# Half-unit loading and splitting of the first two weight units, with the gain transpose moved to the front of the start-up

A Trainium2 kernel in raw Bass, reviewed for correctness before it was run.

## The reference

~~~python
import jax
import jax.numpy as jnp
from jax import lax
import numpy as np
D_MODEL = 1024
BATCH = 1
SEQ = 512
DEPTH = 2
N_A_LAYERS = DEPTH // 2
N_B_LAYERS = DEPTH - N_A_LAYERS
A_HEADS = 8
A_HEAD_DIM = D_MODEL // A_HEADS
MOBA_BLOCK = 256
MOBA_TOPK = 3
MOBA_Q_CHUNK = 64
B_HEADS = 8
QK_NOPE_DIM = 128
QK_ROPE_DIM = 64
V_HEAD_DIM = D_MODEL // B_HEADS
Q_LORA_RANK = D_MODEL // 2
KV_LORA_RANK = D_MODEL // 4
MLA_Q_BLOCK = 128
D_FF = ((8 * D_MODEL // 3 + 255) // 256) * 256
ROPE_THETA = 10000.0
NORM_EPS = 1e-6
N_SUBLAYER_NORMS = 6
kernel_name = "yoco_moba_mla_macaron_sandwich"
def rms_norm(x, g):
    xf = x.astype(jnp.float32)
    y = xf * lax.rsqrt(jnp.mean(xf * xf, axis=-1, keepdims=True) + NORM_EPS)
    return (y * g.astype(jnp.float32)).astype(x.dtype)
def rope_tables(seq_len, dim):
    inv_freq = 1.0 / (ROPE_THETA ** (jnp.arange(0, dim, 2, dtype=jnp.float32) / dim))
    ang = jnp.arange(seq_len, dtype=jnp.float32)[:, None] * inv_freq[None, :]
    return jnp.cos(ang), jnp.sin(ang)
def apply_rope(x, cos, sin):
    half = x.shape[-1] // 2
    xf = x.astype(jnp.float32)
    x1, x2 = xf[..., :half], xf[..., half:]
    return jnp.concatenate([x1 * cos - x2 * sin, x1 * sin + x2 * cos], axis=-1).astype(x.dtype)
def swiglu(h, w1, w3, w2):
    return (jax.nn.silu(h @ w1) * (h @ w3)) @ w2
def moba_attention(q, k, v):
    bsz, nh, s_len, dh = q.shape
    nb = -(-s_len // MOBA_BLOCK)
    pad = nb * MOBA_BLOCK - s_len
    k_blk = jnp.pad(k, ((0, 0), (0, 0), (0, pad), (0, 0))).reshape(bsz, nh, nb, MOBA_BLOCK, dh)
    v_blk = jnp.pad(v, ((0, 0), (0, 0), (0, pad), (0, 0))).reshape(bsz, nh, nb, MOBA_BLOCK, dh)
    k_mean = jnp.mean(k_blk.astype(jnp.float32), axis=3)
    k_sel = min(MOBA_TOPK, nb - 1)
    scale = dh ** -0.5
    key_off = jnp.arange(MOBA_BLOCK)
    n_chunks = s_len // MOBA_Q_CHUNK
    gather = jax.vmap(jax.vmap(lambda blocks, idx: blocks[idx]))
    def chunk(c):
        start = c * MOBA_Q_CHUNK
        qc = lax.dynamic_slice_in_dim(q, start, MOBA_Q_CHUNK, axis=2)
        qpos = start + jnp.arange(MOBA_Q_CHUNK)
        own = start // MOBA_BLOCK
        logits = []
        top_i = None
        if k_sel > 0:
            gate = jnp.einsum('bhqd,bhnd->bhqn', qc.astype(jnp.float32), k_mean)
            gate = jnp.where(jnp.arange(nb) < own, gate, -jnp.inf)
            _, top_i = lax.top_k(gate, k_sel)
            valid = jnp.arange(k_sel) < own
            for s in range(k_sel):
                kg = gather(k_blk, top_i[..., s])
                l = jnp.einsum('bhqd,bhqkd->bhqk', qc, kg).astype(jnp.float32) * scale
                logits.append(jnp.where(valid[s], l, -jnp.inf))
        k_own = lax.dynamic_index_in_dim(k_blk, own, axis=2, keepdims=False)
        v_own = lax.dynamic_index_in_dim(v_blk, own, axis=2, keepdims=False)
        l_own = jnp.einsum('bhqd,bhkd->bhqk', qc, k_own).astype(jnp.float32) * scale
        causal = (own * MOBA_BLOCK + key_off)[None, :] <= qpos[:, None]
        logits.append(jnp.where(causal, l_own, -jnp.inf))
        p = jax.nn.softmax(jnp.concatenate(logits, axis=-1), axis=-1).astype(v.dtype)
        out = jnp.einsum('bhqk,bhkd->bhqd', p[..., k_sel * MOBA_BLOCK:], v_own)
        for s in range(k_sel):
            vg = gather(v_blk, top_i[..., s])
            out = out + jnp.einsum('bhqk,bhqkd->bhqd', p[..., s * MOBA_BLOCK:(s + 1) * MOBA_BLOCK], vg)
        return out
    outs = lax.map(chunk, jnp.arange(n_chunks))
    return outs.transpose(1, 2, 0, 3, 4).reshape(bsz, nh, s_len, dh)
def moba_mixer(h, w_qkv, w_o, cos_h, sin_h):
    bsz, s_len, _ = h.shape
    qkv = (h @ w_qkv).reshape(bsz, s_len, 3, A_HEADS, A_HEAD_DIM)
    q = apply_rope(qkv[:, :, 0], cos_h, sin_h).transpose(0, 2, 1, 3)
    k = apply_rope(qkv[:, :, 1], cos_h, sin_h).transpose(0, 2, 1, 3)
    v = qkv[:, :, 2].transpose(0, 2, 1, 3)
    o = moba_attention(q, k, v)
    return o.transpose(0, 2, 1, 3).reshape(bsz, s_len, A_HEADS * A_HEAD_DIM) @ w_o
def mla_shared_kv(h, kv_in_norm, w_dkv_kr, kv_norm, w_ukv, cos_r, sin_r):
    bsz, s_len, _ = h.shape
    ckr = rms_norm(h, kv_in_norm) @ w_dkv_kr
    c_kv = rms_norm(ckr[..., :KV_LORA_RANK], kv_norm)
    k_rope = apply_rope(ckr[..., KV_LORA_RANK:], cos_r, sin_r)
    kv = (c_kv @ w_ukv).reshape(bsz, s_len, B_HEADS, QK_NOPE_DIM + V_HEAD_DIM)
    return kv[..., :QK_NOPE_DIM], k_rope, kv[..., QK_NOPE_DIM:]
def mla_mixer(h, w_dq, q_norm, w_uq, w_o, k_nope, k_rope, v, cos_rh, sin_rh):
    bsz, s_len, _ = h.shape
    cq = rms_norm(h @ w_dq, q_norm)
    q = (cq @ w_uq).reshape(bsz, s_len, B_HEADS, QK_NOPE_DIM + QK_ROPE_DIM)
    q_nope = q[..., :QK_NOPE_DIM]
    q_rope = apply_rope(q[..., QK_NOPE_DIM:], cos_rh, sin_rh)
    scale = (QK_NOPE_DIM + QK_ROPE_DIM) ** -0.5
    kpos = jnp.arange(s_len)
    def block(i):
        s0 = i * MLA_Q_BLOCK
        qn = lax.dynamic_slice_in_dim(q_nope, s0, MLA_Q_BLOCK, axis=1)
        qr = lax.dynamic_slice_in_dim(q_rope, s0, MLA_Q_BLOCK, axis=1)
        logits = (jnp.einsum('bqhd,bkhd->bhqk', qn, k_nope)
                  + jnp.einsum('bqhd,bkd->bhqk', qr, k_rope)).astype(jnp.float32) * scale
        qpos = s0 + jnp.arange(MLA_Q_BLOCK)
        logits = jnp.where(kpos[None, :] <= qpos[:, None], logits, -jnp.inf)
        p = jax.nn.softmax(logits, axis=-1).astype(v.dtype)
        return jnp.einsum('bhqk,bkhd->bqhd', p, v)
    o = lax.map(block, jnp.arange(s_len // MLA_Q_BLOCK))
    o = o.transpose(1, 0, 2, 3, 4).reshape(bsz, s_len, B_HEADS * V_HEAD_DIM)
    return o @ w_o
def setup_inputs(seed: int = 0) -> dict:
    key = jax.random.key(seed)
    ks = jax.random.split(key, 20)
    def w(k, shape, fan_in):
        return jax.random.normal(k, shape, jnp.float32) * fan_in ** -0.5
    def gain(k, shape):
        return 1.0 + 0.02 * jax.random.normal(k, shape, jnp.float32)
    return {
        'x': jax.random.normal(ks[0], (BATCH, SEQ, D_MODEL), jnp.float32),
        'norm_gains': gain(ks[1], (DEPTH, N_SUBLAYER_NORMS, D_MODEL)),
        'ffn_w1': w(ks[2], (DEPTH, 2, D_MODEL, D_FF), D_MODEL),
        'ffn_w3': w(ks[3], (DEPTH, 2, D_MODEL, D_FF), D_MODEL),
        'ffn_w2': w(ks[4], (DEPTH, 2, D_FF, D_MODEL), D_FF),
        'moba_w_qkv': w(ks[5], (N_A_LAYERS, D_MODEL, 3 * A_HEADS * A_HEAD_DIM), D_MODEL),
        'moba_w_o': w(ks[6], (N_A_LAYERS, A_HEADS * A_HEAD_DIM, D_MODEL), A_HEADS * A_HEAD_DIM),
        'mla_w_dq': w(ks[7], (N_B_LAYERS, D_MODEL, Q_LORA_RANK), D_MODEL),
        'mla_q_norm': gain(ks[8], (N_B_LAYERS, Q_LORA_RANK)),
        'mla_w_uq': w(ks[9], (N_B_LAYERS, Q_LORA_RANK, B_HEADS * (QK_NOPE_DIM + QK_ROPE_DIM)), Q_LORA_RANK),
        'mla_w_o': w(ks[10], (N_B_LAYERS, B_HEADS * V_HEAD_DIM, D_MODEL), B_HEADS * V_HEAD_DIM),
        'kv_in_norm': gain(ks[11], (D_MODEL,)),
        'w_dkv_kr': w(ks[12], (D_MODEL, KV_LORA_RANK + QK_ROPE_DIM), D_MODEL),
        'kv_norm': gain(ks[13], (KV_LORA_RANK,)),
        'w_ukv': w(ks[14], (KV_LORA_RANK, B_HEADS * (QK_NOPE_DIM + V_HEAD_DIM)), KV_LORA_RANK),
    }
def reference(x, norm_gains, ffn_w1, ffn_w3, ffn_w2, moba_w_qkv, moba_w_o, mla_w_dq, mla_q_norm,
              mla_w_uq, mla_w_o, kv_in_norm, w_dkv_kr, kv_norm, w_ukv):
    s_len = x.shape[1]
    cos_a, sin_a = rope_tables(s_len, A_HEAD_DIM)
    cos_r, sin_r = rope_tables(s_len, QK_ROPE_DIM)
    k_nope = k_rope = v_sh = None
    for l in range(DEPTH):
        g = norm_gains[l]
        x = x + 0.5 * rms_norm(swiglu(rms_norm(x, g[0]), ffn_w1[l, 0], ffn_w3[l, 0], ffn_w2[l, 0]), g[1])
        hn = rms_norm(x, g[2])
        if l < N_A_LAYERS:
            mix = moba_mixer(hn, moba_w_qkv[l], moba_w_o[l], cos_a[:, None, :], sin_a[:, None, :])
        else:
            j = l - N_A_LAYERS
            mix = mla_mixer(hn, mla_w_dq[j], mla_q_norm[j], mla_w_uq[j], mla_w_o[j],
                            k_nope, k_rope, v_sh, cos_r[:, None, :], sin_r[:, None, :])
        x = x + rms_norm(mix, g[3])
        x = x + 0.5 * rms_norm(swiglu(rms_norm(x, g[4]), ffn_w1[l, 1], ffn_w3[l, 1], ffn_w2[l, 1]), g[5])
        if l == N_A_LAYERS - 1:
            k_nope, k_rope, v_sh = mla_shared_kv(x, kv_in_norm, w_dkv_kr, kv_norm, w_ukv, cos_r, sin_r)
    return x
_drawn_inputs = setup_inputs
def setup_inputs(seed=0):
    import zlib
    import numpy as np
    out = dict(_drawn_inputs(seed))
    spreads = {}
    factors = {'mla_q_norm': 8.0, 'kv_in_norm': 5.434, 'kv_norm': 5.03}
    for name, (base, spread) in spreads.items():
        noise = np.random.default_rng([zlib.crc32(name.encode()), seed]).standard_normal(out[name].shape)
        drawn = base * np.exp(spread * noise) if base else spread * noise
        out[name] = jnp.asarray(drawn.astype(out[name].dtype))
    for name, factor in factors.items():
        out[name] = (out[name] * factor).astype(out[name].dtype)
    return out
~~~

## The kernel before

This version passed the check below.

Parts that the change does not touch are left out, as marked.

~~~python
from contextlib import ExitStack
import concourse.bass as bass
from concourse import mybir
ALU = mybir.AluOpType
ACT = mybir.ActivationFunctionType
F32 = mybir.dt.float32
F32R = mybir.dt.float32r
AX_X = mybir.AxisListType.X
P = 128
SLOTS = 4
UT = 8
NEG = -3.0e38
def yoco_kernel(nc: bass.Bass, x, norm_gains, ffn_w1, ffn_w3, ffn_w2, moba_w_qkv, moba_w_o, mla_w_dq,
                mla_q_norm, mla_w_uq, mla_w_o, kv_in_norm, w_dkv_kr, kv_norm, w_ukv,
                rope_a, rope_r, out):
    _, S, D = x.shape
    L, _, _, FF = ffn_w1.shape
    KD = D // P
    KF = FF // P
    TS = S // P
    HEADS = moba_w_o.shape[1] // P
    QR = mla_w_dq.shape[2]
    KQ = QR // P
    KVR = kv_norm.shape[0]
    KK = KVR // P
    ROPE = w_dkv_kr.shape[1] - KVR
    HQ = P + ROPE
    RH = ROPE // 2
    A_SCALE = float(P) ** -0.5
    B_SCALE = float(HQ) ** -0.5
    EPS = 1e-6
    DOWN = [min(UT, KF - s) for s in range(0, KF, UT)]
    ND = len(DOWN)
    assert KD == UT and KF == 22 and ND == 3 and TS == 4 and HEADS == 8 and ROPE == 64 and KQ == 4 and KK == 2
    FS, KH = 6, KD // 2
    FAST = KF - FS
    FFN_U = [(UT, 1)] * (2 * FS) + [(UT, 1), (UT, 1), (UT + KH, 0), (0, 0)] * FAST + [(n, 1) for n in DOWN] * KD
    MOBA_U = [(UT, 1)] * (3 * HEADS + KD)
    KV_U = [(UT, 1)] * KK + [(UT // 2, 4)] * 2
    MLA_U = [(UT, 1)] * KQ + [(KQ, 4), (UT, 3), (UT, 3)] * (HEADS // 2) + [(UT, 1)] * KD
    stages = [FFN_U, MOBA_U, FFN_U, [], FFN_U[:SLOTS] + KV_U + FFN_U[SLOTS:], MLA_U, FFN_U]
    KV_ST = 4
    KV_U0 = sum(len(s) for s in stages[:KV_ST]) + SLOTS
    TAIL_FFN, TAIL_WO = (KD - 2, KD - 1), (KD - 4, KD - 3, KD - 2, KD - 1)
    FFN_R, WO_R = 2 * FS + KD + len(TAIL_FFN), KD + len(TAIL_WO)
    results = [FFN_R, 3 * HEADS + WO_R, FFN_R, 0, FFN_R + KK + 1, KQ + 7 * (HEADS // 2) + WO_R, FFN_R]
    units = [u for s in stages for u in s]
    NU = len(units)
    U0 = [sum(len(s) for s in stages[:i]) for i in range(len(stages))]
    R0 = [sum(results[:i]) for i in range(len(stages))]
    assert all(u % SLOTS == 0 for u in U0)
    FFN_STAGE = {0: 0, 2: 1, 4: 2, 6: 3}
    def tile_unit(u, f):
        return u + 2 * FS + 4 * (f - FS)
    def down_unit(u):
        return tile_unit(u, KF)
    raw_slot = {u: u % SLOTS for u in range(NU)}
    for st in FFN_STAGE:
        for f in range(FS, KF):
            w = tile_unit(U0[st] + (len(KV_U) if st == KV_ST else 0), f)
            raw_slot.update({w: 2 * (f % 2), w + 1: 2 * (f % 2) + 1})
    landed, in_slot = [], [0] * SLOTS
    for u, (_, dmas) in enumerate(units):
# ... lines 64 to 66 left out
    POST_FFN, POST_WO = (N_F0, N_F1, N_F2, N_F3), (N_MOBA, N_MLA)
    TAIL = [TAIL_FFN if n in POST_FFN else TAIL_WO if n in POST_WO else () for n in range(14)]
    LAST = [len(tail) for tail in TAIL]
    SQUARES, ADDS = [4] * 14, [6] * 14
# ... lines 71 to 81 left out
    HALF = S // 2
    HT = TS // 2
# ... lines 84 to 86 left out
    GROUPS, OUT_GROUPS = ((0, 2), (2, 5), (5, KD)), tuple((k, k + 2) for k in range(0, KD, 2))
# ... lines 88 to 91 left out
    G_KVIN = L * 6 * KD
    G_Q = G_KVIN + KD
    G_KV = G_Q + KQ
    NG = G_KV + KK
    with ExitStack() as ctx:
# ... lines 97 to 123 left out
        T = [sb(f"tmp{i}", [P, S]) for i in range(4)]
# ... lines 125 to 157 left out
        HID = ((0, 3), (3, 6), (6, 10), (10, 14), (14, 18), (18, 21), (21, 22))
# ... lines 159 to 171 left out
        POFF = [P * c * (c + 1) // 2 for c in range(TS + 1)]
        prob = over("prob", [P, POFF[TS]])
        TOFF = [sum((TS - i) * P for i in range(j)) + P * (j == TS - 1) for j in range(TS)]
# ... lines 175 to 186 left out
        BANK = [(0, 2 * P), (0, 0), (1, 0), (2, 0)]
        PIECES = [(0,), (1,), (2, 3)]
        acc = [ctx.enter_context(nc.psum_tensor(f"acc{i}", [P, S], F32)) for i in range(4)]
        duo = [ctx.enter_context(nc.psum_tensor(f"duo{i}", [P, 2 * S], F32)) for i in range(2)]
# ... lines 191 to 202 left out
            if n in POST_FFN:
                return ((acc[2], acc[3]), (sco[1], sco[2]))[e]
            return ((acc[2], acc[3], acc[0], acc[1]), (sco[1], sco[2], acc[2], acc[3]))[e]
        def last_square(n, i):
            return (T[1], T[2], T[0], Rb)[i]
        att_banks, att_free = {}, {}
        for st, special in ((1, {6: aux}), (5, {KQ: sco[1], KQ + 1: sco[2]})):
            att_banks[st] = [special.get(rr, acc[rr if rr < 4 else rr % 2]) for rr in range(results[st] - WO_R)]
            att_free[st] = [max([i + 1 for i in range(rr) if att_banks[st][i] is b], default=0)
                            for rr, b in enumerate(att_banks[st])]
        wo_bank = (acc[0], acc[1], sco[1], sco[2])
        def sem(name):
            return ctx.enter_context(nc.semaphore(name))
        raw_full = [sem(f"raw_full{i}") for i in range(SLOTS)]
        w_hi = sem("w_hi")
        w_lo = sem("w_lo")
        unit_done = sem("unit_done")
        head_psum = sem("head_psum")
        half_psum = sem("half_psum")
        evacuated = sem("evacuated")
        const_ready = sem("const_ready")
        gains_in = sem("gains_in")
        gains_psum = sem("gains_psum")
        gains_ready = sem("gains_ready")
        x_in = [sem(f"x_in{c}") for c in range(TS)]
        x_psum = sem("x_psum")
        x_copied = sem("x_copied")
        x_ready = sem("x_ready")
        xhi_ready = sem("xhi_ready")
        xg_ready = sem("xg_ready")
        y_ready = sem("y_ready")
# ... lines 234 to 331 left out
        def _(sp):
            def slot_free(u):
                if isinstance(u, int) and u < SLOTS:
                    return
                sp.wait_ge(w_lo, u - SLOTS + 1)
            def load(slot, j, src):
                n, w = src.shape[1], src.shape[2]
                sp.dma_start(raw[:, slot, j:j + n, 0:w], src).then_inc(raw_full[slot], 16)
            def rope_columns(even, odd):
                return ((0, even), (RH, odd), (2 * RH, even + RH), (3 * RH, odd + RH))
            def kpn(w):
                return w.rearrange("(k p) n -> p k n", p=P)
            def ffn(st, layer, i):
                w1, w3 = kpn(ffn_w1[layer, i]), kpn(ffn_w3[layer, i])
                w2 = kpn(ffn_w2[layer, i])
                def up(f, j, free):
                    for a, w in enumerate((w1, w3)):
                        free(a)
                        load(2 * j + a, 0, w[:, :, bass.ds(f * P, P)])
                if st == 0:
                    for e in range(2):
                        load_x(e)
                        for a, w in enumerate((w1, w3)):
                            load(2 * e + a, 0, w[:, :, e * P:(e + 1) * P])
                else:
                    for f in range(2):
                        up(f, f, lambda a: slot_free(U0[st] + 2 * f + a))
                u0 = U0[st]
                if st == KV_ST:
                    shared_kv()
                    u0 += len(KV_U)
                for f in range(2, FS + 2):
                    up(f, f % 2, lambda a: slot_free(u0 + 2 * f + a))
                def read(w):
                    sp.wait_ge(w_lo, w + 2)
                with sp.Fori(FS // 2 + 1, KF // 2) as it:
                    for j in range(2):
                        up(2 * it + j, j, lambda a: read(tile_unit(u0, 2 * it + j - 2)))
                d0 = down_unit(u0)
# ... lines 371 to 382 left out
            def shared_kv():
                dkv = kpn(w_dkv_kr)
                plain(KV_U0, dkv, range(0, KVR, P))
                for part in range(2):
                    u = KV_U0 + KK + part
                    slot_free(u)
                    for c, src in rope_columns(KVR, KVR):
                        sp.dma_start(raw[:, u % SLOTS, 0:UT // 2, c:c + RH],
                                     dkv[:, part * UT // 2:(part + 1) * UT // 2, src:src + RH]
                                     ).then_inc(raw_full[u % SLOTS], 16)
            def load_x(e):
                for c in range(HT * e, HT * (e + 1)):
                    sp.dma_start(xin[:, c], x[0, c * P:(c + 1) * P]).then_inc(x_in[c], 16)
# ... lines 396 to 404 left out
            for g in range(HEADS // 2):
                slot_free(u)
                for c, src in rope_columns(HQ * 2 * g + P, HQ * (2 * g + 1) + P):
                    sp.dma_start(raw[:, u % SLOTS, 0:KQ, c:c + RH], uq[:, :, src:src + RH]
                                 ).then_inc(raw_full[u % SLOTS], 16)
                u += 1
                for h in (2 * g, 2 * g + 1):
# ... lines 412 to 426 left out
        def _(pool):
            g = nc.gpsimd
            g.memset(ident[:], 0.0).then_inc(const_ready, 1)
            pool.wait_ge(const_ready, 1)
            g.affine_select(out=ident[:], in_=ident[:], compare_op=ALU.not_equal, fill=1.0, base=0,
# ... lines 432 to 435 left out
            g.memset(neghalf[:, 0:TS], -0.5).then_inc(const_ready, 1)
            def rsqrt(ev, cols=slice(0, TS)):
                pool.wait_ge(var_ready, ev + 1)
                g.tensor_tensor(rtok[:, cols], var[:, cols], neghalf[:, cols], ALU.pow).then_inc(rtok_ready, 1)
# ... lines 440 to 470 left out
            post_norm(N_MLA)
            rsqrt(RT0[N_PRE5])
            post_norm(N_F3)
        @block.scalar
        def _(act):
            s = nc.scalar
            COPY, SQUARE, EXP, SILU = ACT.Copy, ACT.Square, ACT.Exp, ACT.Silu
            def split_hi(slot, tiles, u, count):
                act.wait_ge(raw_full[slot], count)
                if not (isinstance(u, int) and u < SLOTS):
                    act.wait_ge(unit_done, u - SLOTS + 1)
                s.activation(wh[:, slot, 0:tiles], raw[:, slot, 0:tiles], COPY).then_inc(w_hi, 1)
            def split(u):
                if u < NU:
                    split_hi(u % SLOTS, units[u][0], u, landed[u])
            def square(n, i, src):
                bufs = 1 if n in POST_FFN else 3
                if i == 0:
                    act.wait_ge(var_psum, EV0[n])
                if i > bufs:
                    act.wait_ge(sumsq_added, A0[n] + i - bufs)
                s.activation((square_buf(n, i) if i else sumsq)[:], src, SQUARE).then_inc(sq_ready, 1)
            def y_tile(m, bank, g_post, cols=slice(0, S)):
                s.activation(y[:, m, cols], bank[:, cols], COPY, scale=gains[:, g_post + m:g_post + m + 1]
                             ).then_inc(evacuated, 1)
            def tail_square(n, u_end, e, i):
                if e == 0:
                    act.wait_ge(half_psum, HALF0[n] + i + 1)
                else:
                    step = ND if n in POST_FFN else 1
                    act.wait_ge(unit_done, u_end - step * (LAST[n] - 1 - i))
# ... lines 502 to 505 left out
            def x_hi(t, e, m, groups, gcol):
                group = [k for k, (a, b) in enumerate(groups) if a <= m < b][0]
                act.wait_ge(x_ready, X0[t] + len(groups) * e + group + 1)
                s.activation(xg[:, 0, m, half(e)], xT[:, m, half(e)], COPY,
                             scale=gains[:, gcol + m:gcol + m + 1]).then_inc(xhi_ready, 1)
            def x_squares(t, n, e):
                act.wait_ge(x_ready, X0[t] + (len(GROUPS) if t else 2) * (e + 1))
# ... lines 513 to 543 left out
            def ffn(st, n_post, g_pre, g_post, kv=None):
# ... lines 545 to 564 left out
                for f in range(2, FS - 1):
# ... lines 566 to 570 left out
                    if f == FS - 2:
                        for i in range(4):
                            act.wait_ge(tsum_ready, 4 * nth + 4)
                            s.activation(tx[:, i, 0], tsum[:, i], COPY).then_inc(tx_hi, 1)
                    plain_gate(f)
                def tile_hi(f, i, slot, count, free):
                    dst, src = wh[:, min(i, 1)], raw[:, slot + min(i, 1)]
                    if i == 0:
                        act.wait_ge(raw_full[slot], count)
                    else:
                        act.wait_ge(ssum_ready, 4 * (G0 + f - FS) + 2 * i)
                    if i == 2:
                        dst, src = wh[:].rearrange("p s k n -> p (s k) n")[:, 2 * UT:3 * UT + KH], ssum[:]
                    act.wait_ge(unit_done, free)
                    s.activation(dst, src, COPY).then_inc(w_hi, 1 + (i == 2))
                def first_hi(i):
                    w = tile_unit(u, FS)
                    tile_hi(FS, i, 2 * (FS % 2), landed[w], w - (3, 2, 0)[i])
# ... lines 589 to 591 left out
                def x_part(i):
# ... lines 593 to 595 left out
                    else:
                        act.wait_ge(unit_done, tile_unit(u, FS))
                    s.activation(xg[:, 0, ks, cols], xn[:, ks, cols], COPY).then_inc(xb_hi, 1)
                for i in range(3):
                    x_part(i)
# ... lines 601 to 603 left out
                def first_product(f, j):
                    act.wait_ge(prod_psum, 2 * (G0 + f - FS) + 1)
                    s.activation(usum[:, 0], tile_banks(j)[0][:, half(0)], COPY).then_inc(m1_copied, 1)
                def fast_gate(f):
                    act.wait_ge(rows_ready, 2 * (G0 + f - FS) + 1)
# ... lines 609 to 621 left out
                def hidden_hi(i):
                    a, b = HID[i]
                    act.wait_ge(hid_ready, F0 + b)
                    s.activation(hT[:, hi_tile(a):hi_tile(a) + b - a], hid[:, a:b], COPY).then_inc(hid_hi, 1)
                w, d0 = tile_unit(u, KF - 1), down_unit(u)
                hidden_hi(0)
                first_product(KF - 1, 1)
                split(d0)
                act.wait_ge(w_lo, d0)
                hidden_hi(1)
                split(d0 + 1)
# ... lines 633 to 651 left out
            def exchange(products, count, bufs=rope_q):
                act.wait_ge(products, count)
                for i, o in ((P // 2, 0), (0, P // 2)):
                    s.activation(bufs[2][o:o + P // 2], bufs[0][i:i + P // 2], COPY).then_inc(swapped, 1)
            def part(dst, src=T[3][:]):
                s.activation(dst, src, COPY).then_inc(part_hi, 1)
            def softmax_exp(n):
                act.wait_ge(nmx_ready, n + 1)
# ... lines 660 to 675 left out
            def o_split(n):
                act.wait_ge(pv_psum, n + 1)
                s.activation(o_of(n, 0), aux[:], COPY).then_inc(o_hi, 1)
            def v_split(n):
                act.wait_ge(vT_psum, n + 1)
                s.activation(values_of(n)[0], vT_bank(n)[:].rearrange("p (t d) -> p t d", d=P), COPY
                             ).then_inc(v_hi, 1)
            def out_proj(u, n, g_post):
                for m in range(TAIL_WO[0]):
                    split(u + m + SLOTS)
                    act.wait_ge(unit_done, u + m + 1)
                    square(n, m, wo_bank[m][:])
                    y_tile(m, wo_bank[m], g_post)
            s.dma_start(gin[0:G_KVIN], norm_gains.rearrange("l s (k f) -> (l s k) f", f=P)).then_inc(gains_in, 16)
            s.dma_start(gin[G_KVIN:G_Q], kv_in_norm.rearrange("(k f) -> k f", f=P)).then_inc(gains_in, 16)
            s.dma_start(gin[G_Q:G_KV], mla_q_norm.rearrange("a (k f) -> (a k) f", f=P)).then_inc(gains_in, 16)
            s.dma_start(gin[G_KV:NG], kv_norm.rearrange("(k f) -> k f", f=P)).then_inc(gains_in, 16)
            act.wait_ge(const_ready, 3)
            s.activation(mx[:], neghalf[:, 0:TS], COPY)
            def x_copy(e, q):
                act.wait_ge(x_psum, KD // 2 * e + q + 1)
                s.activation(xT[:, 2 * q:2 * q + 2, half(e)],
                             x_bank[q][:].rearrange("p (k s) -> p k s", k=2), COPY).then_inc(x_copied, 1)
            for e in range(2):
                x_copy(e, 1)
                for m in range(KD):
                    if e == 0 and m < 2:
                        split(m)
                        act.wait_ge(gains_ready, 1)
                    if m == 4:
                        x_copy(e, 3)
                    if m // 2 % 2:
                        act.wait_ge(x_copied, 2 * e + m // 4 + 1)
                    else:
                        act.wait_ge(x_ready, 2 * e + m // 4 + 1)
                    s.activation(xg[:, 0, m, half(e)], xT[:, m, half(e)], COPY,
                                 scale=gains[:, m:m + 1]).then_inc(xhi_ready, 1)
                if e == 0:
                    split(2)
                    split(3)
                    s.dma_start(cosT[:], rope_a[0]).then_inc(table_in, 16)
                    s.dma_start(sinT[:], rope_a[1]).then_inc(table_in, 16)
                x_squares(X_LOAD, N_PRE0, e)
            split(4)
# ... lines 720 to 791 left out
            for i in range(KK):
                s.activation(ckT[:, 0, i], ck[:, i], COPY).then_inc(cq_hi, 1)
            for i in range(2):
                s.activation(krT[:, i, 0], ck[:, KK], COPY, scale=row_half[:, i:i + 1]).then_inc(cq_hi, 1)
            def cq_hi_of(m):
                act.wait_ge(unit_done, u + m + 1)
# ... lines 798 to 857 left out
                    tail_square(N_F3, NU, e, i)
                    tail_y(N_F3, e, i, gain(1, 5, 0))
            for i in (0, 1, 2, 3, 5, 7):
                act.wait_ge(x_psum, KD + i + 1)
                s.activation(*out_copy(i), COPY).then_inc(copied_act, 1)
        @block.vector
        def _(dve):
            v = nc.vector
            def split_lo(slot, tiles, u):
                dve.wait_ge(w_hi, u + 1)
                v.tensor_tensor(wl[:, slot, 0:tiles], raw[:, slot, 0:tiles], f32(wh[:, slot, 0:tiles]),
                                ALU.subtract).then_inc(w_lo, 1)
            def split(u):
                if u < NU:
                    split_lo(u % SLOTS, units[u][0], u)
            def add_square(n, i):
                dve.wait_ge(sq_ready, SQ0[n] + i + 1)
                dve.wait_ge(sumsq_added, A0[n] + i - 1)
                v.tensor_tensor(sumsq[:], sumsq[:], square_buf(n, i)[:], ALU.add).then_inc(sumsq_added, 1)
            def norm_var(n, e=0, cols=slice(0, TS)):
                dve.wait_ge(var_psum, EV0[n] + e + 1)
                v.tensor_scalar(var[:, cols], norm_bank[e][:, cols], EPS, None, ALU.add).then_inc(var_ready, 1)
            def norm_diag(n, e, factor, diag, cols=slice(0, TS)):
                dve.wait_ge(rtok_ready, RT0[n] + e + 1)
                w = cols.stop - cols.start
                v.scalar_tensor_tensor(out=diag[:, cols.start * P:cols.stop * P].rearrange("p (t q) -> p t q", q=P),
                                       in0=ident[:].unsqueeze(1).broadcast_to([P, w, P]), scalar=factor,
                                       in1=rtok[:, cols].unsqueeze(2).broadcast_to([P, w, P]),
                                       op0=ALU.mult, op1=ALU.mult).then_inc(diag_ready, 1)
            def norm_factor(n):
                dve.wait_ge(r_psum, SPREAD0[n] + 1)
                v.tensor_copy(Rb[:], aux[:]).then_inc(r_ready, 1)
                dve.wait_ge(r_ready, EV0[n] + 1)
            def gated_split(t, nth, m, gcol, dst, cols):
                dve.wait_ge(xhi_ready, XG0[t] + nth + 1)
                v.scalar_tensor_tensor(out=dst[:, 1, m, cols], in0=xT[:, m, cols],
                                       scalar=gains[:, gcol + m:gcol + m + 1], in1=f32(dst[:, 0, m, cols]),
                                       op0=ALU.mult, op1=ALU.subtract).then_inc(xg_ready, 1)
            def post_var(n, e):
                norm_var(n, e, slice(HT * e, HT * (e + 1)))
# ... lines 898 to 965 left out
            def ffn(st, n_post, kv=None):
# ... lines 967 to 969 left out
                def scaled(f, a):
                    dve.wait_ge(unit_done, u + 2 * f + a + 1)
                    if a:
                        dve.wait_ge(hid_ready, F0 + f)
                    v.tensor_tensor(T[2 * a][:], acc[2 * (f % 2) + a][:], Rb[:], ALU.mult).then_inc(evacuated, 1)
                def gated(f, dst, src):
                    dve.wait_ge(silu_ready, F0 + f + 1)
# ... lines 977 to 1104 left out
                def hidden_lo(i):
                    a, b = HID[i]
                    dve.wait_ge(hid_hi, len(HID) * nth + i + 1)
                    v.tensor_tensor(hT[:, a:b], hid[:, a:b], f32(hT[:, hi_tile(a):hi_tile(a) + b - a]),
                                    ALU.subtract).then_inc(hid_lo, 1)
                f, d0 = KF - 1, down_unit(u)
                w, g, banks = tile_unit(u, f), G0 + f - FS, tile_banks(1)
# ... lines 1112 to 1138 left out
            def part(n, dst, src):
                dve.wait_ge(part_hi, n + 1)
                v.tensor_tensor(dst[:, 1], src[:], f32(dst[:, 0]), ALU.subtract).then_inc(part_lo, 1)
            steps = [0]
            def step(ins):
# ... lines 1144 to 1177 left out
            def o_split(n):
                dve.wait_ge(o_hi, n + 1)
                v.tensor_tensor(o_of(n, 1), aux[:], f32(o_of(n, 0)), ALU.subtract).then_inc(o_lo, 1)
            def v_split(n):
                dve.wait_ge(v_hi, n + 1)
                v_h, v_l = values_of(n)
                v.tensor_tensor(v_l, vT_bank(n)[:].rearrange("p (t d) -> p t d", d=P), f32(v_h),
                                ALU.subtract).then_inc(v_lo, 1)
            def out_proj(u, n):
                for m in range(TAIL_WO[0]):
                    split(u + m + SLOTS)
                    if m:
                        add_square(n, m)
            for i in range(2):
                for j in range(4):
                    v.memset(row_half[j * RH:(j + 1) * RH, i:i + 1], 1.0 if j % 2 == i else 0.0)
            for e in range(2):
                for q in (0, 2):
                    dve.wait_ge(x_psum, KD // 2 * e + q + 1)
                    v.tensor_copy(xT[:, 2 * q:2 * q + 2, half(e)],
                                  x_bank[q][:].rearrange("p (k s) -> p k s", k=2)).then_inc(x_ready, 1)
                    if e == 0 and q == 0:
                        dve.wait_ge(gains_psum, 1)
                        v.tensor_copy(gains[:, 0:NG], acc[3][:, 0:NG]).then_inc(gains_ready, 1)
                        dve.wait_ge(gains_ready, 1)
                for m in range(KD):
                    if e == 0 and m < 2:
                        split(m)
                    if m // 2 % 2:
                        dve.wait_ge(x_copied, 2 * e + m // 4 + 1)
                    else:
                        dve.wait_ge(x_ready, 2 * e + m // 4 + 1)
                    gated_split(X_LOAD, KD * e + m, m, gain(0, 0, 0), xg, half(e))
                if e == 0:
                    split(2)
                    split(3)
            pre_norm(N_PRE0, 0)
            norm_factor(N_PRE0)
            ffn(0, N_F0)
            x_update(X_F0, N_F0, 0.5, gain(0, 2, 0), U0[1], R0[1])
            u, r = U0[1], R0[1]
            pre_norm(N_PRE1, u)
            norm_factor(N_PRE1)
# ... lines 1221 to 1317 left out
            for i in range(KK):
                dve.wait_ge(cq_hi, i + 1)
                v.tensor_tensor(ckT[:, 1, i], ck[:, i], f32(ckT[:, 0, i]), ALU.subtract).then_inc(cq_lo, 1)
            for i in range(2):
                dve.wait_ge(cq_hi, KK + i + 1)
# ... lines 1323 to 1349 left out
            def rotated():
                dve.wait_ge(part_hi, parts[0] + 1)
                v.tensor_tensor(qrT[:, 1], T[3][:], f32(qrT[:, 0]), ALU.subtract).then_inc(part_lo, 1)
                parts[0] += 1
            parts = [2 * HEADS]
# ... lines 1355 to 1422 left out
        def _(pe):
# ... lines 1424 to 1428 left out
            def tiles(dst, slot, first, n, moving, start=True, stop=True, before=None, k0=0):
# ... lines 1430 to 1435 left out
                return ins
            def from_x(buf, cols=slice(0, S)):
                return lambda k: (buf[:, 0, k, cols], buf[:, 1, k, cols])
            def mean(n, e=0, width=D, cols=range(TS), parts=None):
                pe.wait_ge(sumsq_added, A0[n + 1] - (LAST[n] - 1 if LAST[n] and e == 0 else 0))
                if LAST[n]:
                    pe.wait_ge(sq_last, SQ_LAST0[n] + LAST[n] * (e + 1))
# ... lines 1443 to 1448 left out
                        ins = t.matmul(norm_bank[e][:, c:c + 1], src[:, c * P:(c + 1) * P], mean_w[width][:],
                                       start=i == 0, stop=i == len(parts) - 1)
                ins.then_inc(var_psum, 1)
            def spread(n, e=0, cols=slice(0, S), diag=T[3]):
                pe.wait_ge(diag_ready, SPREAD0[n] + e + 1)
                t.matmul(norm_bank[e][:, cols], ones[:], diag[:, cols], start=True, stop=True).then_inc(r_psum, 1)
            def post_mean(n, e):
                mean(n, e, D, range(HT * e, HT * (e + 1)),
                     [sumsq[:], last_square(n, LAST[n] - 1)[:]])
            def post_spread(n, e):
                spread(n, e, half(e))
            def unit(u, dst, moving, n=UT, **kw):
                pe.wait_ge(w_lo, u + 1)
                tiles(dst, u % SLOTS, 0, n, moving, **kw).then_inc(unit_done, 1)
            def pair(u, banks, buf, xg0, cols, done, streamed, after=None):
                pe.wait_ge(w_lo, u + 2)
                for k in range(UT):
                    if streamed:
                        pe.wait_ge(xg_ready, xg0 + k + 1)
                    for a in range(2):
                        ins = product(banks[a][:, cols], wh[:, (u + a) % SLOTS, k], wl[:, (u + a) % SLOTS, k],
                                      buf[:, 0, k, cols], buf[:, 1, k, cols], k == 0, k == UT - 1)
                        if k == UT - 1 and done:
                            ins.then_inc(unit_done, 1)
                    if after is not None:
                        after(k)
            def quad(st, xg0, n_post, n_pre, between=None):
                u, r = U0[st], R0[st]
                def among(p, e):
                    def after(k):
                        first = e == 0
                        if first and n_post is not None and (p, k) == (0, 1):
                            post_mean(n_post, 1)
# ... lines 1482 to 1502 left out
            def ffn(st, xg0, n_last, n_pre, n_post, between=None):
# ... lines 1504 to 1516 left out
                i = 2 * FS - 1
                pe.wait_ge(w_lo, u + i + 1)
                pe.wait_ge(evacuated, r + i - 3)
                for k0, n in ((0, KH), (KH, KH + 2)):
                    tiles(acc[i % 4][:], i % SLOTS, 0, n, from_x(xg), start=k0 == 0, stop=False, k0=k0
                          ).then_inc(x_passed, 1)
                tiles(acc[i % 4][:], i % SLOTS, 0, KD, from_x(xg), start=False, k0=KH + 2).then_inc(unit_done, 1)
                def quarter(i, j):
                    return lambda k: (xg[:, 0, KH * i + k, half(j)], xg[:, 1, KH * i + k, half(j)])
                def xsum(i):
                    return lambda k: (tx[:, i, 0, k], tx[:, i, 1, k])
                def fast(f, j, first=False):
# ... lines 1529 to 1535 left out
                    pe.wait_ge(hid_ready, KF * nth + f - 1)
                    pe.wait_ge(w_lo, w + 1)
                    x_wait(xb_lo, 1)
                    tiles(sums[:, half(0)], 0, 0, KH, quarter(0, 0)).then_inc(prod_psum, 1)
                    x_wait(xb_lo, 3)
                    tiles(pairs[:, half(0)], 0, KH, KH, quarter(1, 0)).then_inc(unit_done, 1)
                    pe.wait_ge(w_lo, w + 2)
                    x_wait(tx_lo, 2)
                    tiles(rest[:, HALF:2 * HALF], 1, 0, KH, xsum(0))
                    tiles(rest[:, 0:HALF], 1, KH, KH, xsum(1)).then_inc(unit_done, 1)
                    pe.wait_ge(w_lo, w + 4)
                    x_wait(tx_lo, 4)
                    pe.wait_ge(m1_copied, g + 1)
                    tiles(sums[:, half(1)], 2, 0, KH, xsum(2)).then_inc(prod_psum, 1)
                    x_wait(xb_lo, 4)
                    tiles(pairs[:, half(1)], 2, KH, KH, quarter(1, 1))
                    tiles(rest[:, 2 * HALF:3 * HALF], 3, 0, KH, xsum(3)).then_inc(unit_done, 2)
                for j in range(2):
                    fast(FS + j, j, j == 0)
# ... lines 1555 to 1558 left out
                hid0 = {a: len(HID) * nth + i + 1 for i, (a, _) in enumerate(HID)}
                def hidden(s, cols=slice(0, S)):
                    return lambda k: (hT[:, hi_tile(UT * s + k), cols], hT[:, UT * s + k, cols])
                def down(m, s, dst, cols=slice(0, S), before=None):
                    w = d0 + ND * m + s
                    pe.wait_ge(w_lo, w + 1)
                    return tiles(dst[:, cols], w % SLOTS, 0, DOWN[s], hidden(s, cols), start=s == 0,
                                 stop=s == ND - 1, before=before)
                for m in range(TAIL_FFN[0]):
# ... lines 1568 to 1571 left out
                    for s in range(ND):
                        def late(k, s=s):
                            if UT * s + k in hid0:
                                pe.wait_ge(hid_lo, hid0[UT * s + k])
                        down(m, s, acc[m % 4], before=late if m == 0 else None).then_inc(unit_done, 1)
                a, b = TAIL_FFN
                banks = [tail_banks(n_post, e) for e in range(2)]
# ... lines 1579 to 1646 left out
            def out_proj(st, u, r, n, heads, last_scores):
                att = R0[st] + r
                last = heads + HEADS - 1
                def heads_out(cols=slice(0, S)):
                    return lambda k: (o_of(heads + k, 0)[:, cols], o_of(heads + k, 1)[:, cols])
                def heads_done(m, first, end):
                    if first == 0:
                        pe.wait_ge(w_lo, u + m + 1)
                    return tiles(wo_bank[m][:], (u + m) % SLOTS, 0, end, heads_out(), start=first == 0,
                                 stop=end == HEADS, k0=first)
# ... lines 1657 to 1680 left out
                for i, m in enumerate(TAIL_WO):
                    if i > 1:
                        pe.wait_ge(evacuated, att + i - 1)
                    pe.wait_ge(w_lo, u + m + 1)
                    tiles(tail_banks(n, 0)[i][:, half(0)], (u + m) % SLOTS, 0, UT, heads_out(half(0))
                          ).then_inc(half_psum, 1)
                for i, m in enumerate(TAIL_WO):
                    def first_norm(k, i=i):
                        if (i, k) == (0, 3):
                            post_mean(n, 0)
                        if (i, k) == (1, 1):
                            post_spread(n, 0)
                    pe.wait_ge(evacuated, att + i + 3)
                    unit(u + m, tail_banks(n, 1)[i][:, half(1)], heads_out(half(1)), before=first_norm)
            pe.wait_ge(const_ready, 3)
            def x_transposes(e):
                for c in range(HT * e, HT * (e + 1)):
                    pe.wait_ge(x_in[c], 16)
                for q in range(KD // 2):
                    if e:
                        pe.wait_ge((x_ready, x_copied)[q % 2], q // 2 + 1)
                    for k in (2 * q, 2 * q + 1):
                        for c in range(HT):
                            o = HALF * (k % 2) + P * c
                            ins = t.transpose(x_bank[q][:, o:o + P], xin[:, HT * e + c, k * P:(k + 1) * P], ident[:])
                    ins.then_inc(x_psum, 1)
                    if e == 0 and q == 1:
                        pe.wait_ge(gains_in, 64)
                        t.transpose(acc[3][:, 0:NG], gin[0:NG, :], ident[0:NG, 0:NG]).then_inc(gains_psum, 1)
            x_transposes(0)
            ffn(0, XG0[X_LOAD], None, N_PRE0, N_F0, between=lambda: x_transposes(1))
            u, r = U0[1], R0[1]
            quad(1, XG0[X_F0], N_F0, N_PRE1)
            def qkv_unit(rr):
                unit(u + rr, att_dst(1, rr), from_x(xg))
            qkv_unit(4)
            qkv_unit(5)
            value_transposes(0, r + 3)
            def moba_scores(h):
                pe.wait_ge(part_lo, 2 * (h + 1))
                scores(h)
            for h in range(HEADS - 1):
                moba_scores(h)
                if h:
# ... lines 1725 to 1740 left out
            def head_part(a, h, before=None):
                first, n = {"q": (0, KQ), "k": (KQ, KK), "v": (KQ + KK, KK)}[a]
                w = mla_unit(h // 2, h)
                pe.wait_ge(w_lo, w + 1)
                return tiles(att_dst(5, mla_rr[a, h]), w % SLOTS, first, n, q_of(h) if a == "q" else from_x(ckT),
                             before=before)
# ... lines 1747 to 1795 left out
_INS = ["x", "norm_gains", "ffn_w1", "ffn_w3", "ffn_w2", "moba_w_qkv", "moba_w_o", "mla_w_dq", "mla_q_norm",
# ... lines 1797 to 1804 left out
def kernel(**inputs):
# ... lines 1806 to 1816 left out
    for name, a in arrays.items():
        args.append(nc.dram_tensor(name, a.shape, _mybir.dt.from_np(a.dtype), kind="ExternalInput").ap())
    shape = inputs["x"].shape
    args.append(nc.dram_tensor("out_0_dram", shape, _mybir.dt.float32, kind="ExternalOutput").ap())
# ... lines 1821 to 1824 left out
~~~

## The change

The change shortens the start of the first FFN. Weight units 0 and 1 arrive as two half-unit DMAs each, and their high/low split is done per half, so the first matmuls can begin once tiles 0 to 3 of both weights are ready. New semaphores `first_hi` and `first_lo` carry the first halves, while `w_hi` and `w_lo` still count whole units. The gain transpose and its copy move ahead of the x transposes, so that gains are ready before any x tile needs them.

~~~diff
--- before.py
+++ after.py
@@ -44,8 +44,9 @@
     TAIL_FFN, TAIL_WO = (KD - 2, KD - 1), (KD - 4, KD - 3, KD - 2, KD - 1)
     FFN_R, WO_R = 2 * FS + KD + len(TAIL_FFN), KD + len(TAIL_WO)
     results = [FFN_R, 3 * HEADS + WO_R, FFN_R, 0, FFN_R + KK + 1, KQ + 7 * (HEADS // 2) + WO_R, FFN_R]
     units = [u for s in stages for u in s]
+    units[0] = units[1] = (UT, 2)
     NU = len(units)
     U0 = [sum(len(s) for s in stages[:i]) for i in range(len(stages))]
     R0 = [sum(results[:i]) for i in range(len(stages))]
     assert all(u % SLOTS == 0 for u in U0)
@@ -214,8 +215,10 @@
         def sem(name):
             return ctx.enter_context(nc.semaphore(name))
         raw_full = [sem(f"raw_full{i}") for i in range(SLOTS)]
         w_hi = sem("w_hi")
+        first_hi = sem("first_hi")
+        first_lo = sem("first_lo")
         w_lo = sem("w_lo")
         unit_done = sem("unit_done")
         head_psum = sem("head_psum")
         half_psum = sem("half_psum")
@@ -348,12 +351,15 @@
                     for a, w in enumerate((w1, w3)):
                         free(a)
                         load(2 * j + a, 0, w[:, :, bass.ds(f * P, P)])
                 if st == 0:
-                    for e in range(2):
-                        load_x(e)
+                    load_x(0)
+                    for k in (0, KH):
                         for a, w in enumerate((w1, w3)):
-                            load(2 * e + a, 0, w[:, :, e * P:(e + 1) * P])
+                            load(a, k, w[:, k:k + KH, 0:P])
+                    load_x(1)
+                    for a, w in enumerate((w1, w3)):
+                        load(2 + a, 0, w[:, :, P:2 * P])
                 else:
                     for f in range(2):
                         up(f, f, lambda a: slot_free(U0[st] + 2 * f + a))
                 u0 = U0[st]
@@ -482,8 +488,12 @@
                 s.activation(wh[:, slot, 0:tiles], raw[:, slot, 0:tiles], COPY).then_inc(w_hi, 1)
             def split(u):
                 if u < NU:
                     split_hi(u % SLOTS, units[u][0], u, landed[u])
+            def split_first(u, half_done):
+                act.wait_ge(raw_full[u], 16 * (half_done + 1))
+                k = slice(KH * half_done, KH * (half_done + 1))
+                s.activation(wh[:, u, k], raw[:, u, k], COPY).then_inc(w_hi if half_done else first_hi, 1)
             def square(n, i, src):
                 bufs = 1 if n in POST_FFN else 3
                 if i == 0:
                     act.wait_ge(var_psum, EV0[n])
@@ -696,13 +706,17 @@
                 act.wait_ge(x_psum, KD // 2 * e + q + 1)
                 s.activation(xT[:, 2 * q:2 * q + 2, half(e)],
                              x_bank[q][:].rearrange("p (k s) -> p k s", k=2), COPY).then_inc(x_copied, 1)
             for e in range(2):
+                if e == 0:
+                    split_first(0, 0)
                 x_copy(e, 1)
+                if e == 0:
+                    split_first(1, 0)
+                    act.wait_ge(gains_ready, 1)
                 for m in range(KD):
-                    if e == 0 and m < 2:
-                        split(m)
-                        act.wait_ge(gains_ready, 1)
+                    if e == 0 and m in (2, 3):
+                        split_first(m - 2, 1)
                     if m == 4:
                         x_copy(e, 3)
                     if m // 2 % 2:
                         act.wait_ge(x_copied, 2 * e + m // 4 + 1)
@@ -869,8 +883,16 @@
                                 ALU.subtract).then_inc(w_lo, 1)
             def split(u):
                 if u < NU:
                     split_lo(u % SLOTS, units[u][0], u)
+            def split_first(u, half_done):
+                if half_done:
+                    dve.wait_ge(w_hi, u + 1)
+                else:
+                    dve.wait_ge(first_hi, u + 1)
+                k = slice(KH * half_done, KH * (half_done + 1))
+                v.tensor_tensor(wl[:, u, k], raw[:, u, k], f32(wh[:, u, k]), ALU.subtract
+                                ).then_inc(w_lo if half_done else first_lo, 1)
             def add_square(n, i):
                 dve.wait_ge(sq_ready, SQ0[n] + i + 1)
                 dve.wait_ge(sumsq_added, A0[n] + i - 1)
                 v.tensor_tensor(sumsq[:], sumsq[:], square_buf(n, i)[:], ALU.add).then_inc(sumsq_added, 1)
@@ -1190,20 +1212,22 @@
                         add_square(n, m)
             for i in range(2):
                 for j in range(4):
                     v.memset(row_half[j * RH:(j + 1) * RH, i:i + 1], 1.0 if j % 2 == i else 0.0)
+            dve.wait_ge(gains_psum, 1)
+            v.tensor_copy(gains[:, 0:NG], acc[3][:, 0:NG]).then_inc(gains_ready, 1)
+            dve.wait_ge(gains_ready, 1)
             for e in range(2):
                 for q in (0, 2):
                     dve.wait_ge(x_psum, KD // 2 * e + q + 1)
                     v.tensor_copy(xT[:, 2 * q:2 * q + 2, half(e)],
                                   x_bank[q][:].rearrange("p (k s) -> p k s", k=2)).then_inc(x_ready, 1)
-                    if e == 0 and q == 0:
-                        dve.wait_ge(gains_psum, 1)
-                        v.tensor_copy(gains[:, 0:NG], acc[3][:, 0:NG]).then_inc(gains_ready, 1)
-                        dve.wait_ge(gains_ready, 1)
                 for m in range(KD):
-                    if e == 0 and m < 2:
-                        split(m)
+                    if e == 0 and m == 0:
+                        split_first(0, 0)
+                        split_first(1, 0)
+                    if e == 0 and m in (2, 3):
+                        split_first(m - 2, 1)
                     if m // 2 % 2:
                         dve.wait_ge(x_copied, 2 * e + m // 4 + 1)
                     else:
                         dve.wait_ge(x_ready, 2 * e + m // 4 + 1)
@@ -1460,10 +1484,12 @@
             def unit(u, dst, moving, n=UT, **kw):
                 pe.wait_ge(w_lo, u + 1)
                 tiles(dst, u % SLOTS, 0, n, moving, **kw).then_inc(unit_done, 1)
             def pair(u, banks, buf, xg0, cols, done, streamed, after=None):
-                pe.wait_ge(w_lo, u + 2)
+                pe.wait_ge(*((w_lo, u + 2) if u else (first_lo, 2)))
                 for k in range(UT):
+                    if u == 0 and k == KH:
+                        pe.wait_ge(w_lo, 2)
                     if streamed:
                         pe.wait_ge(xg_ready, xg0 + k + 1)
                     for a in range(2):
                         ins = product(banks[a][:, cols], wh[:, (u + a) % SLOTS, k], wl[:, (u + a) % SLOTS, k],
@@ -1693,8 +1719,11 @@
                     pe.wait_ge(evacuated, att + i + 3)
                     unit(u + m, tail_banks(n, 1)[i][:, half(1)], heads_out(half(1)), before=first_norm)
             pe.wait_ge(const_ready, 3)
             def x_transposes(e):
+                if e == 0:
+                    pe.wait_ge(gains_in, 64)
+                    t.transpose(acc[3][:, 0:NG], gin[0:NG, :], ident[0:NG, 0:NG]).then_inc(gains_psum, 1)
                 for c in range(HT * e, HT * (e + 1)):
                     pe.wait_ge(x_in[c], 16)
                 for q in range(KD // 2):
                     if e:
@@ -1703,11 +1732,8 @@
                         for c in range(HT):
                             o = HALF * (k % 2) + P * c
                             ins = t.transpose(x_bank[q][:, o:o + P], xin[:, HT * e + c, k * P:(k + 1) * P], ident[:])
                     ins.then_inc(x_psum, 1)
-                    if e == 0 and q == 1:
-                        pe.wait_ge(gains_in, 64)
-                        t.transpose(acc[3][:, 0:NG], gin[0:NG, :], ident[0:NG, 0:NG]).then_inc(gains_psum, 1)
             x_transposes(0)
             ffn(0, XG0[X_LOAD], None, N_PRE0, N_F0, between=lambda: x_transposes(1))
             u, r = U0[1], R0[1]
             quad(1, XG0[X_F0], N_F0, N_PRE1)
~~~

## The check

The check is the build for the chip, then a run in the instruction-level simulator with its race detector on. The run must end, and the outputs must be finite and agree with the reference within bounds. The ways it can end:

A. it passes
B. a data race: two accesses to the same memory (SBUF, PSUM or DRAM) that nothing orders, a PSUM bank conflict among them
C. a semaphore race: a wait that different increments can meet, or an increment or clear that is not ordered with a wait and can change what the wait sees
D. deadlock or hang: instructions wait on each other for ever, whether the build finds the cycle, the simulator stops, or the run times out
E. NaN or inf turns up in an output or on the way
F. wrong values: finite, but they differ from the reference by more than the check allows
G. a read of memory that was never written or still holds another tile's data, or an access out of bounds
H. the build refuses the kernel: no space, an operand or instruction that the hardware rules do not allow, or a check of the builder such as low-precision accumulation
I. the chip stops the program with an error

## The review, before the run

**Least trusted place: `raw_full[0]` and `raw_full[1]`.** SP now issues `load(a, k, w[:, k:k + KH, 0:P])` for `k in (0, KH)`. Slot 0 therefore receives two DMAs, each with `.then_inc(raw_full[slot], 16)`, and SP has no wait between them. Slot 1 is the same.

ACT reads the first half after `act.wait_ge(raw_full[u], 16 * (half_done + 1))`, which is 16 for `half_done = 0`. At that moment both DMAs can be in flight, with a possible total of 32. The value 16 does not name the first DMA. It can be made of 8 completions from each, or of all 16 from the second.

The Trainium skill's page "DMA: Bandwidth & Descriptors" says that DMAs on one queue are not completed in order, and that a shared semaphore can reach the earlier threshold through the later transfer's increments. Issue from the same SP queue therefore closes nothing. The consumer is `s.activation(wh[:, u, k], raw[:, u, k], COPY)` on tiles 0:4, which may not have landed.

The visible code before the change avoids this pattern:
- `x_in` has one semaphore per chunk.
- `gains_in` takes four DMAs and is awaited only at 64.
- Multi-DMA units are awaited at the full `landed[u]`.
- A slot is reloaded only after a `w_lo` wait, which implies that its earlier DMA has landed.

The second-half wait at 32 is sound, because 32 needs both transfers.

**Later counts on `raw_full`.** `units[0] = units[1] = (UT, 2)` precedes the `landed` loop, so unit 0 counts 32 and unit 4 counts 48. The loop's body is omitted, but it takes the DMA count from `units`, as it already does for four-DMA units. Safe.

**`w_hi` and `w_lo`.** Only the second half increments them, once per unit. After units 0 to 3 both stand at 4, as before. `slot_free(4)` waits for `w_lo >= 1`. That comes from DVE's second-half subtract of unit 0, which follows the first-half subtract in DVE order, so raw slot 0 is fully read. Safe.

**`first_hi` and `first_lo`.** ACT increments `first_hi` for u = 0 and then u = 1, and DVE waits for 1 and 2. DVE increments `first_lo` twice, and PE waits for 2. PE reads tiles 0:4 of `wh` and `wl` after that, and waits for `w_lo >= 2` at k = 4. Both e passes of the first pair take this branch. The pair at u = 2 still waits for `w_lo >= 4`. Safe.

**Names.** ACT's inner function `first_hi(i)` is local to `ffn`. `split_first` sits outside it and sees the semaphore. Safe.

**Deadlock.** PE transposes gains after `gains_in >= 64`, whose DMAs ACT issues before its first blocking wait. DVE copies gains, then x banks 0 and 2, which need only PE. ACT does `split_first(0, 0)`, `x_copy(e, 1)`, `split_first(1, 0)`, then waits for gains. DVE's waits on `first_hi` are met before ACT needs anything further than `x_ready`. At m = 2 and 3 ACT needs `raw_full >= 32` and its own `x_copied >= 1`, and DVE then needs `w_hi` 1 and 2. No cycle.

**PSUM bank `acc[3]`.** PE writes the gains there before the x transposes, and DVE copies them out before every x copy and split. PE's later FFN writes follow waits on `xg_ready` and `w_lo`, which come after that copy in DVE order. The old code wrote `acc[3]` between x banks without a further wait, so `x_bank` cannot share it. Safe.

**Shapes and numerics.** Each half writes `raw[:, slot, k:k+4, 0:128]` and the halves are disjoint. NG is 96 + 8 + 4 + 2 = 110, within 128. The arithmetic is unchanged. Both halves are written before the full-unit reads.

A detector that treats each DMA's increment as separately ordered should object at the wait for 16. It could instead report the raw buffer itself as a data race. The change passes only if same-queue completions are taken as FIFO.

Chances: A 0.20, B 0.08, C 0.66, D 0.02, E 0.01, F 0.01, G 0.01, H 0.01, I 0.00.

Forecast: C

## The result

The version failed with a semaphore race.

~~~text
SemaphoreRace: Activation (I-887) waits for semaphore $100 raw_full0 >= 16, which can be met by SP (I-116) (incremented it to 16) and also by SP (I-118) (incremented it to 32): on hardware the wait may pass after either.
~~~

## The repair

A later version passed the same check. Against the failing version:

~~~diff
--- before.py
+++ after.py
@@ -39,19 +39,18 @@
     KV_U = [(UT, 1)] * KK + [(UT // 2, 4)] * 2
     MLA_U = [(UT, 1)] * KQ + [(KQ, 4), (UT, 3), (UT, 3)] * (HEADS // 2) + [(UT, 1)] * KD
     stages = [FFN_U, MOBA_U, FFN_U, [], FFN_U[:SLOTS] + KV_U + FFN_U[SLOTS:], MLA_U, FFN_U]
     KV_ST = 4
     KV_U0 = sum(len(s) for s in stages[:KV_ST]) + SLOTS
     TAIL_FFN, TAIL_WO = (KD - 2, KD - 1), (KD - 4, KD - 3, KD - 2, KD - 1)
     FFN_R, WO_R = 2 * FS + KD + len(TAIL_FFN), KD + len(TAIL_WO)
     results = [FFN_R, 3 * HEADS + WO_R, FFN_R, 0, FFN_R + KK + 1, KQ + 7 * (HEADS // 2) + WO_R, FFN_R]
     units = [u for s in stages for u in s]
-    units[0] = units[1] = (UT, 2)
     NU = len(units)
     U0 = [sum(len(s) for s in stages[:i]) for i in range(len(stages))]
     R0 = [sum(results[:i]) for i in range(len(stages))]
     assert all(u % SLOTS == 0 for u in U0)
     FFN_STAGE = {0: 0, 2: 1, 4: 2, 6: 3}
     def tile_unit(u, f):
         return u + 2 * FS + 4 * (f - FS)
     def down_unit(u):
         return tile_unit(u, KF)
@@ -210,18 +209,19 @@
         for st, special in ((1, {6: aux}), (5, {KQ: sco[1], KQ + 1: sco[2]})):
             att_banks[st] = [special.get(rr, acc[rr if rr < 4 else rr % 2]) for rr in range(results[st] - WO_R)]
             att_free[st] = [max([i + 1 for i in range(rr) if att_banks[st][i] is b], default=0)
                             for rr, b in enumerate(att_banks[st])]
         wo_bank = (acc[0], acc[1], sco[1], sco[2])
         def sem(name):
             return ctx.enter_context(nc.semaphore(name))
         raw_full = [sem(f"raw_full{i}") for i in range(SLOTS)]
         w_hi = sem("w_hi")
+        first_in = [sem(f"first_in{i}") for i in range(2)]
         first_hi = sem("first_hi")
         first_lo = sem("first_lo")
         w_lo = sem("w_lo")
         unit_done = sem("unit_done")
         head_psum = sem("head_psum")
         half_psum = sem("half_psum")
         evacuated = sem("evacuated")
         const_ready = sem("const_ready")
         gains_in = sem("gains_in")
@@ -347,21 +347,22 @@
             def ffn(st, layer, i):
                 w1, w3 = kpn(ffn_w1[layer, i]), kpn(ffn_w3[layer, i])
                 w2 = kpn(ffn_w2[layer, i])
                 def up(f, j, free):
                     for a, w in enumerate((w1, w3)):
                         free(a)
                         load(2 * j + a, 0, w[:, :, bass.ds(f * P, P)])
                 if st == 0:
                     load_x(0)
-                    for k in (0, KH):
-                        for a, w in enumerate((w1, w3)):
-                            load(a, k, w[:, k:k + KH, 0:P])
+                    for a, w in enumerate((w1, w3)):
+                        sp.dma_start(raw[:, a, 0:KH], w[:, 0:KH, 0:P]).then_inc(first_in[a], 16)
+                    for a, w in enumerate((w1, w3)):
+                        load(a, KH, w[:, KH:KD, 0:P])
                     load_x(1)
                     for a, w in enumerate((w1, w3)):
                         load(2 + a, 0, w[:, :, P:2 * P])
                 else:
                     for f in range(2):
                         up(f, f, lambda a: slot_free(U0[st] + 2 * f + a))
                 u0 = U0[st]
                 if st == KV_ST:
                     shared_kv()
@@ -484,19 +485,19 @@
             def split_hi(slot, tiles, u, count):
                 act.wait_ge(raw_full[slot], count)
                 if not (isinstance(u, int) and u < SLOTS):
                     act.wait_ge(unit_done, u - SLOTS + 1)
                 s.activation(wh[:, slot, 0:tiles], raw[:, slot, 0:tiles], COPY).then_inc(w_hi, 1)
             def split(u):
                 if u < NU:
                     split_hi(u % SLOTS, units[u][0], u, landed[u])
             def split_first(u, half_done):
-                act.wait_ge(raw_full[u], 16 * (half_done + 1))
+                act.wait_ge(raw_full[u] if half_done else first_in[u], 16)
                 k = slice(KH * half_done, KH * (half_done + 1))
                 s.activation(wh[:, u, k], raw[:, u, k], COPY).then_inc(w_hi if half_done else first_hi, 1)
             def square(n, i, src):
                 bufs = 1 if n in POST_FFN else 3
                 if i == 0:
                     act.wait_ge(var_psum, EV0[n])
                 if i > bufs:
                     act.wait_ge(sumsq_added, A0[n] + i - bufs)
                 s.activation((square_buf(n, i) if i else sumsq)[:], src, SQUARE).then_inc(sq_ready, 1)
~~~

## Which parts matter

Each of these was run through the same check:

- only the part of the repair at lines 48 to 48 (from `units[0] = units[1] = (UT, 2)`) of the failing version: failed with a semaphore race, as before
- only the part of the repair at lines 219 to 219 (from `first_hi = sem("first_hi")`) of the failing version: failed with a semaphore race, as before
- the repair without its part at lines 48 to 48 (from `units[0] = units[1] = (UT, 2)`) of the failing version: deadlocked ("DeadlockException: Deadlock detected! / simulate(): machine quiescent with 11 timeline(s) still parked — deadlock: /   core 0 I-133: parked on SemWait { wait: SyncWait { sync_type: semaphore, id: 109, ant_name: Some("w_lo"), wait_mode: sem_ge_imm, wait_value: Some(5), wait_reg: None }, receive_overhead_ns: 0 }")
- the repair without its part at lines 356 to 358 (from `for k in (0, KH):`) of the failing version: deadlocked ("DeadlockException: Deadlock detected! / simulate(): machine quiescent with 14 timeline(s) still parked — deadlock: /   core 0 I-125: parked on SemWait { wait: SyncWait { sync_type: semaphore, id: 109, ant_name: Some("w_lo"), wait_mode: sem_ge_imm, wait_value: Some(1), wait_reg: None }, receive_overhead_ns: 0 }")
- the repair without its part at lines 493 to 493 (from `act.wait_ge(raw_full[u], 16 * (half_done + 1))`) of the failing version: deadlocked ("DeadlockException: Deadlock detected! / simulate(): machine quiescent with 45 timeline(s) still parked — deadlock: /   core 0 I-125: parked on SemWait { wait: SyncWait { sync_type: semaphore, id: 109, ant_name: Some("w_lo"), wait_mode: sem_ge_imm, wait_value: Some(1), wait_reg: None }, receive_overhead_ns: 0 }")

## Why

**The fault.** SP issues the first two units as halves:

`load(a, k, w[:, k:k + KH, 0:P])` inside `for k in (0, KH):`

`load` ends in `.then_inc(raw_full[slot], 16)`, so slot 0 gets two DMAs on `raw_full[0]`. The only SP instruction between them is slot 1's first half; nothing waits.

In code order they come first and third of the four half loads. That fits SP's I-116 and I-118, the pair named in the message.

ACT's first use is `split_first(0, 0)`, which executes `act.wait_ge(raw_full[u], 16 * (half_done + 1))` with the value 16. By then SP may have issued both DMAs. Their total is 32, and 16 is not the full count of all that is in flight. The tool says this: the wait "can be met by SP (I-116) (incremented it to 16) and also by SP (I-118) (incremented it to 32)".

Slot 1 has the same form. The message names only `raw_full0`, so slot 1 was not separately reported. The second-half wait at 32 needs both DMAs. The next increment of `raw_full[0]`, from unit 4, comes only after SP's `slot_free(4)`, hence after `w_lo >= 1`.

**The repair.** Three changes must agree, and a new pair of semaphores serves them.
- The first halves now count on `first_in[a]`, the second halves on `raw_full[a]`.
- ACT waits with `act.wait_ge(raw_full[u] if half_done else first_in[u], 16)`. Each 16 is then the full count of one DMA.
- `units[0] = units[1] = (UT, 2)` goes away, because `raw_full` again receives 16 per unit here.

This cures the ordering and does not merely quiet the checker: no other DMA can supply `first_in[u]`.

**What the partial runs decide.** Removing only the `units` line, or adding only the declaration of `first_in`, left the race. The runs that leave one part out show three of the four parts to be needed:
- With the `units` line kept, the run deadlocked on `w_lo >= 5`. Unit 4 still expects 48, but slot 0 receives 16 for unit 0 and 16 for unit 4. ACT's split of unit 4 cannot proceed, and `w_lo` stops at 4. The parked I-133 fits SP's `slot_free(8)`.
- With the old loads kept, nothing increments `first_in`. ACT's first split waits for ever, and `w_lo` stays at 0. The parked I-125 fits SP's `slot_free(4)`, which needs 1.
- With the old ACT wait kept, the second-half split needs `raw_full[0] >= 32` but only 16 has been supplied. In SP's order the next increment is unit 4's load, which stands behind `slot_free(4)`. That wants `w_lo >= 1`, which DVE raises only after ACT's second-half split. ACT and SP therefore wait for each other.

The attribution of parked instruction numbers to SP is inferred from code order; the tool lines do not name the engine.

**What has nothing to do with it.** `first_hi`, `first_lo`, the half splits on DVE, the two-step wait in `pair` and the earlier gain transpose all remain unchanged in the version that passed.

The evidence does not show whether the simulated values were right in the failing version.

## On a chip

It could do harm on a chip. The Trainium skill's page "DMA: Bandwidth & Descriptors" says that with two DMAs in flight on one semaphore, early engine completions of the later one can fill the count, and it reports stale partitions on trn2 from such a wait. Here ACT could then copy weights of tiles 0 to 3 that have not landed; this kernel was not run on a chip.

## The review in hindsight

The forecast was right. The deciding step was to count the increments of one semaphore that can be in flight against the value awaited: "At that moment both DMAs can be in flight, with a possible total of 32. The value 16 does not name the first DMA." The message states the same two increments, to 16 and to 32. Clearing `first_lo` and the moved gain transpose also held up, since those pieces stand in the version that passed. The waits at 32 do not stand there, so clearing them rests on the code alone.

One illustration is too strong: that the 16 could come from "all 16 from the second" DMA. Both halves span 128 partitions, which by the cited page's rule puts each on the same sixteen engines, and an engine's increment lands only after its earlier writes. The second DMA's sixteen would then imply the first's. The mixed case, with some engines counted twice and others not at all, is enough for the fault.

## What to carry to other kernels

When one load is cut into pieces that can be in flight together, so that a consumer can start early, give each piece that is awaited separately its own semaphore, or wait only for the full total. A threshold below the full count of the DMAs that can be in flight on one semaphore does not name one of them, even when a single queue issues them in order. After moving increments to another semaphore, recount every later threshold on the old one: here a leftover count, an unmoved wait or an unmoved load each turned the race into a deadlock.
